# A change to a kernel

A Trainium2 kernel in Tile for eight cores. Each change is traced through the code before it is run; then its result is given, and at the end why.

## The inputs

From the reference program:

~~~python
D_MODEL = 2048
BATCH = 1
SEQ = 256
DEPTH = 1
CHUNK = 64
N_MEM = 256
RET_WIDTH = D_MODEL // 2
RET_HEADS = 8
RET_HEAD_DIM = RET_WIDTH // RET_HEADS
LRU_WIDTH = D_MODEL - RET_WIDTH
LRU_BLOCKS = 8
LRU_BLOCK_DIM = LRU_WIDTH // LRU_BLOCKS
CONV_WIDTH = 4
LRU_C = 8.0
IN_COLS = 4 * RET_WIDTH + 2 * LRU_WIDTH
XATTN_HEADS = 4
XATTN_HEAD_DIM = D_MODEL // XATTN_HEADS
PEER_HEADS = 8
PEER_N_KEYS = 128
PEER_N_EXPERTS = PEER_N_KEYS * PEER_N_KEYS
PEER_QUERY_DIM = 256
PEER_HALF = PEER_QUERY_DIM // 2
PEER_TOPK = 16
PEER_BLOCK = 128
ROPE_BASE = 10000.0
NORM_EPS = 1e-6
GN_EPS = 1e-5
kernel_name = 'hybrid_retention_rglru_peer_layer'
~~~

## The kernel

This version passes the check below. Parts that the changes do not touch are left out, as marked.

~~~python
import ml_dtypes
import numpy as np
import concourse.bass as bass
from concourse import mybir
F32 = mybir.dt.float32
BF = mybir.dt.bfloat16
FH = mybir.dt.float16
U32 = mybir.dt.uint32
AF = mybir.ActivationFunctionType
ALU = mybir.AluOpType
AX = mybir.AxisListType
KB = 1024
GROUPS = [list(range(8))]
def dump(nc, name, ap):
    pass
# ... lines 16 to 40 left out
def _tables():
# ... lines 42 to 46 left out
        same = (i[:, None] // 64) == (i[None, :] // 64)
# ... lines 48 to 58 left out
    idf = np.eye(128, dtype=np.float32)
    blk = (p[:, None] % 32 == p[None, :] % 32).astype(np.float32)
    f32c = np.concatenate([idf, blk], axis=1)
# ... lines 62 to 65 left out
    bfc = np.concatenate([idf, iota, sel.reshape(128, 64)], axis=1).astype(ml_dtypes.bfloat16)
    return dt, cs, f32c, bfc, idf.astype(np.float16)
def kernel(tc, ins, outs):
# ... lines 69 to 71 left out
    d_dt = nc.inline_tensor(dt_np, name="tab_decay")
    d_cs = nc.inline_tensor(cs_np, name="tab_cs")
    d_f32c = nc.inline_tensor(f32c_np, name="tab_f32c")
    d_bfc = nc.inline_tensor(bfc_np, name="tab_bfc")
    d_idh = nc.inline_tensor(idh_np, name="tab_idh")
    V, S, P, T, Y = nc.vector, nc.scalar, nc.gpsimd, nc.tensor, nc.sync
    pid_y = Y.partition_id()
    pid_v = V.partition_id()
# ... lines 80 to 86 stand in the diff
    ):
        def at(shape, dt, name, kb, sub=0):
            return big.tile(shape, dt, name=name, offset=kb * KB + sub)
        def w_(shape, dt, name):
            return wk.tile(shape, dt, name=name)
        def mm(shape, dt=F32):
            return mmp.tile(shape, dt, name="mm")
        def tp(shape, dt=BF):
# ... lines 95 to 203 stand in the diff
            ps = mm([128, 256])
            for dc in range(16):
# ... lines 206 to 214 stand in the diff
            V.tensor_tensor(r_[:], ps[:], csr[:, 0, :], ALU.mult)
            V.tensor_tensor(b_[0:64, :], ps[64:128, :], csr[64:128, 1, :], ALU.mult)
# ... lines 217 to 263 stand in the diff
        def allgather(dst, src, pat):
            with tc.collective(replica_groups=GROUPS, shared_outs=[dst], sems=1) as cc:
                (recv,) = cc.sems
                inc = cc.remote_dma_broadcast_einops(dst, src, remote_sem=recv, repeat=pat)
                cc.wait_inc(recv, inc, acquire=[dst])
        def alltoall(dst, src, pat, sizes=None):
            with tc.collective(replica_groups=GROUPS, shared_outs=[dst], sems=1) as cc:
# ... lines 271 to 376 stand in the diff
            T.transpose(ktp[:, c, :], knat[:, c, :], idb)
        V.tensor_copy(keysT[:], ktp[:])
        psr, psl = acc([128, 2, 256]), acc([128, 2, 256])
        for ct in range(2):
# ... lines 381 to 404 stand in the diff
            V.scalar_tensor_tensor(src2[:, 0:2, ct, 1, :], h1v, col("xattn_norm_g", ct), src2[:, 0:2, ct, 0, :], ALU.mult, ALU.subtract)
        V.tensor_copy(src2[:, 2:4], src2[:, 0:2])
# ... lines 407 to 434 stand in the diff
            T.matmul(scp[:], qpair[:, jc, 0, :], kpair[:, jc, 0, :], start=(jc == 0), stop=False)
            T.matmul(scp[:], qpair[:, jc, 0, :], kpair[:, jc, 1, :], start=False, stop=False)
            T.matmul(scp[:], qpair[:, jc, 1, :], kpair[:, jc, 0, :], start=False, stop=(jc == 3))
# ... lines 438 to 458 stand in the diff
        psw = acc([128, 2, 256])
        for ct in range(2):
            for j in range(16):
                hh, jc = j // 4, j % 4
                T.matmul(psw[:, ct, :], wxo[:, j, ct * 128:(ct + 1) * 128], og[:, 2 * hh:2 * hh + 2, jc * 128:(jc + 1) * 128],
                         start=(j == 0), stop=(j == 15))
# ... lines 465 to 489 stand in the diff
                ps = tp([128, 8, 128])
                for k in range(8):
                    dc = half * 8 + k
                    T.transpose(ps[:, k, :], us[:, dc * 128:(dc + 1) * 128], idb)
                if half == 0:
                    V.tensor_copy(ut[:, 0:8, :], ps[:])
                else:
                    S.copy(ut[:, 8:16, :], ps[:])
            uT.append(ut)
# ... lines 499 to 527 stand in the diff
                T.matmul(pss[:, t, c, :], pq[:, c, t * 128:(t + 1) * 128], keysT[:, c, :], start=True, stop=True)
        v1 = w_([128, 2, 2, 16], F32, "v1")
        ix = w_([128, 2, 2, 16], U32, "ix")
        ct_ = w_([128, 2, 16], F32, "ct_")
        cp = w_([128, 2, 16], U32, "cp")
        NEG = -1e30
        for t in range(2):
            sc = at([128, 2, 128], F32, "sc%d" % t, 136 + t)
            V.tensor_scalar(sc[:], pss[:, t], r3t[:, t:t + 1], None, ALU.mult)
            if t == 0:
                dump(nc, "sc0", sc[:])
# ... lines 539 to 546 left out
            V.tensor_tensor(cand[:], v1[:, t, 0, :].unsqueeze(2).to_broadcast([128, 16, 16]),
                            v1[:, t, 1, :].unsqueeze(1).to_broadcast([128, 16, 16]), ALU.add)
# ... lines 549 to 562 left out
        ixf = w_([128, 2, 2, 16], F32, "ixf")
        V.tensor_copy(ixf[:], ix[:])
        pij = w_([128, 2, 2, 16], U32, "pij")
        V.tensor_scalar(pij[:, 0], cp[:], 4, None, ALU.logical_shift_right)
        V.tensor_scalar(pij[:, 1], cp[:], 15, None, ALU.bitwise_and)
        pijf = w_([128, 2, 2, 16], F32, "pijf")
        V.tensor_copy(pijf[:], pij[:])
        for c in range(2):
            eq = at([128, 2, 16, 16], F32, "eq%d" % c, 136 + 2 * c)
            for t in range(2):
                V.tensor_tensor(eq[:, t], pijf[:, c, t, :].unsqueeze(2).to_broadcast([128, 16, 16]),
                                iota[:, 0:16].unsqueeze(1).to_broadcast([128, 16, 16]), ALU.is_equal)
                V.tensor_tensor(eq[:, t], eq[:, t], ixf[:, t, c, :].unsqueeze(1).to_broadcast([128, 16, 16]), ALU.mult)
                V.reduce_sum(vals[:, t, c, :], eq[:, t], axis=AX.X)
        dump(nc, "vals", vals[:])
        src5 = at([16, 3, 256], F32, "src5", 140)
        for t in range(2):
            p5 = mm([16, 3, 128])
            for v in range(3):
                T.transpose(p5[:, v, :], vals[:, t, v, :], idf)
            S.copy(src5[:, :, t * 128:(t + 1) * 128], p5[:])
# ... lines 584 to 590 stand in the diff
            for tt in range(4):
                t = t4 * 4 + tt
                oa = oh.tile([128, 128], BF, name="oa")
                ob = oh.tile([128, 128], BF, name="ob")
                V.tensor_scalar(oa[:], iota, t5[:, 0, t:t + 1], t5[:, 2, t:t + 1], ALU.is_equal, ALU.mult)
                V.tensor_scalar(ob[:], iota, t5[:, 1, t:t + 1], None, ALU.is_equal)
                T.matmul(ps[:, tt, :], ob[:], oa[:], start=True, stop=True)
            if t4 % 2 == 0:
# ... lines 599 to 613 stand in the diff
            S.activation(act[:, 2 * k2:2 * k2 + 2, :], ps[:], AF.Gelu_apprx_tanh)
        pw = at([128, 16, 256], BF, "pw", 136)
        for k in range(16):
            V.tensor_tensor(pw[:, k, :].rearrange("p (r t) -> p r t", r=8), act[:, k, :].rearrange("p (r t) -> p r t", r=8),
                            wr[:, :, k, :], ALU.mult)
        hpad = at([128, 2, 2048], BF, "hpad", 168)
        P.memset(hpad[:], 0.0)
        for t in range(2):
            hp = mm([128, 2, 128])
            for ct in range(2):
# ... lines 624 to 630 stand in the diff
            for t in range(2):
# ... lines 632 to 640 stand in the diff
                T.matmul(psf[32 * db:32 * db + 32, :], sel[:, 32 * t:32 * t + 32], r7s[t][:], start=(t == 0), stop=(t == 1))
# ... lines 642 to 648 stand in the diff
        allgather(y8[:], yo[:], "R p f -> S p R f")
        ov = out[0].rearrange("(t r q) (d f) -> d t q r f", t=2, r=8, d=4)
        for db in range(4):
            for t in range(2):
                p0 = db * 32 + t * 16
                (Y if t == 0 else S).dma_start(out=ov[db, t], in_=y8[p0:p0 + 16, :, :])
~~~

## The check

Each version is built for the chip and then run in the instruction-level simulator with its race detector on. The run must end, and the outputs must be finite and agree with the reference within bounds. A version can fail by a data race, a semaphore race, a deadlock, NaN or inf, wrong values, a read of memory that it has not written, or a refusal by the build. The simulator fills memory that was never written with NaN and refuses most reads of bytes that still belong to an earlier tile. Tile gives a tile its slot at its first write; tiles of one tag take their slots in the order in which the code first writes them, while other ready work may be reordered; a deadlock over slots is found when the kernel is built.

## Change 1, to the kernel above

~~~diff
--- before.py
+++ after.py
@@ -80,7 +80,7 @@
     with (
         tc.sbuf_pool(name="big", bufs=1) as big,
         tc.sbuf_pool(name="wk", bufs=1) as wk,
-        tc.sbuf_pool(name="oh", bufs=6) as oh,
+        tc.sbuf_pool(name="oh", bufs=4) as oh,
         tc.psum_pool(name="mm", bufs=4) as mmp,
         tc.psum_pool(name="tp", bufs=2) as tpp,
         tc.psum_pool(name="acc", bufs=2) as accp,
@@ -95,109 +95,149 @@
             return tpp.tile(shape, dt, name="tp")
         def acc(shape, dt=F32):
             return accp.tile(shape, dt, name="acc")
-        xnat = at([128, 2, 2048], BF, "xnat", 32)
-        for t in range(2):
-            Y.dma_start(out=xnat[:, t, :], in_=ins["x"][0, t * 128:(t + 1) * 128, :])
+        def loader(eng, tile3, src3, nsplit):
+            k = tile3.shape[1] // nsplit
+            for i in range(nsplit):
+                eng.dma_start(out=tile3[:, i * k:(i + 1) * k, :], in_=src3[:, i * k:(i + 1) * k, :])
+        xT = at([128, 16, 256], BF, "xT", 88)
+        mT = at([128, 16, 256], BF, "mT", 96)
+        for i in range(2):
+            Y.dma_start_transpose(out=xT[:, i * 8:i * 8 + 8, :], in_=ins["x"][0][:, i * 1024:(i + 1) * 1024])
         bfc = w_([128, 320], BF, "bfc")
-        Y.dma_start(out=bfc[:], in_=d_bfc[:, :])
+        S.dma_start(out=bfc[:], in_=d_bfc[:, :])
         idb, iota, sel = bfc[:, 0:128], bfc[:, 128:256], bfc[:, 256:320]
-        vec = at([48, 128], BF, "vec", 127)
-        V.memset(vec[:], 0.0)
+        vec = at([32, 128], BF, "vec", 127)
+        vec2 = at([16, 128], BF, "vec2", 127, 256)
         row_of = {}
-        r = 0
-        for nm, n in (("mix_norm_g", 16), ("mem_norm_g", 16), ("ret_gn_g", 1), ("conv_w", 4), ("conv_b", 1),
-                      ("b_rg", 1), ("b_ig", 1), ("lru_lambda", 1), ("lru_norm_g", 1), ("xattn_norm_g", 2), ("ffn_norm_g", 2)):
+        V.memset(vec2[:], 0.0)
+        def vload(nm, t, r, n, off):
             a = ins[nm]
-            if nm == "conv_w":
-                src = a[0]
-            elif nm in ("b_rg", "b_ig"):
-                src = a[0]
-            else:
-                src = a[0].rearrange("(k p) -> k p", p=128)
-            S.dma_start(out=vec[r:r + n, :], in_=src)
-            row_of[nm] = r
-            r += n
-        win = at([128, 16, 6, 128], BF, "win", 64)
+            src = a[0] if nm in ("conv_w", "b_rg", "b_ig") else a[0].rearrange("(k p) -> k p", p=128)
+            S.dma_start(out=t[r:r + n, :], in_=src)
+            row_of[nm] = off + r
+        vload("mix_norm_g", vec, 0, 16, 0)
+        vload("mem_norm_g", vec, 16, 16, 0)
+        win = at([128, 16, 6, 128], BF, "win", 0)
         wsrc = ins["w_in"][0].rearrange("(k p) (s h c) -> p k s h c", p=128, s=6, h=8)
         def load_win(s):
             Y.dma_start(out=win[:, :, s, :], in_=wsrc[:, :, s, bass.ds(pid_y, 1), :].rearrange("p k o c -> p k (o c)"))
+        f32c = w_([128, 256], F32, "f32c")
+        S.dma_start(out=f32c[:], in_=d_f32c[:, :])
+        idf, blk = f32c[:, 0:128], f32c[:, 128:256]
+        load_win(4)
+        r = 0
+        for nm, n in (("ret_gn_g", 1), ("conv_w", 4), ("conv_b", 1), ("b_rg", 1), ("b_ig", 1), ("lru_lambda", 1),
+                      ("lru_norm_g", 1), ("xattn_norm_g", 2), ("ffn_norm_g", 2)):
+            vload(nm, vec2, r, n, 32)
+            r += n
+        wrg = at([128, 2, 128], BF, "wrg", 126)
+        S.dma_start(out=wrg[:, 0, :], in_=ins["w_rg"][0, 0])
+        S.dma_start(out=wrg[:, 1, :], in_=ins["w_ig"][0, 0])
         load_win(0)
+        load_win(1)
         cs = at([128, 2, 256], F32, "cs", 120)
         Y.dma_start(out=cs[:], in_=d_cs[:, :, :])
         dtab = at([128, 2, 256], F32, "dtab", 122)
         Y.dma_start(out=dtab[:], in_=d_dt[bass.ds(pid_y, 1), :, :, :].rearrange("o p j i -> p (o j) i"))
-        f32c = w_([128, 256], F32, "f32c")
-        Y.dma_start(out=f32c[:], in_=d_f32c[:, :])
-        idf, blk = f32c[:, 0:128], f32c[:, 128:256]
+        for s in (2, 5, 3):
+            load_win(s)
+        for i in range(2):
+            Y.dma_start_transpose(out=mT[:, i * 8:i * 8 + 8, :], in_=ins["mem"][0][:, i * 1024:(i + 1) * 1024])
+        wxk = at([128, 16, 512], BF, "wxk", 104)
+        loader(Y, wxk, ins["w_xk"][0].rearrange("(k p) n -> p k n", p=128), 2)
+        wout = at([128, 16, 256], BF, "wout", 160)
+        loader(Y, wout, ins["w_out"][0].rearrange("(k p) n -> p k n", p=128), 2)
+        wxv = at([128, 16, 512], BF, "wxv", 128)
+        loader(Y, wxv, ins["w_xv"][0].rearrange("(k p) n -> p k n", p=128), 4)
         idh = w_([128, 128], FH, "idh")
         Y.dma_start(out=idh[:], in_=d_idh[:, :])
-        for s in (1, 2, 3):
-            load_win(s)
-        wrg = at([128, 2, 128], BF, "wrg", 126)
-        Y.dma_start(out=wrg[:, 0, :], in_=ins["w_rg"][0, 0])
-        Y.dma_start(out=wrg[:, 1, :], in_=ins["w_ig"][0, 0])
-        for s in (4, 5):
-            load_win(s)
-        xsl = at([128, 2, 256], BF, "xsl", 190)
-        for t in range(2):
-            Y.dma_start(out=xsl[:, t, :], in_=ins["x"][0, t * 128:(t + 1) * 128, bass.ds(pid_y * 256, 256)])
-        memnat = at([128, 2, 2048], BF, "memnat", 40)
-        for t in range(2):
-            Y.dma_start(out=memnat[:, t, :], in_=ins["mem"][0, t * 128:(t + 1) * 128, :])
-        wout = at([128, 16, 256], BF, "wout", 144)
-        Y.dma_start(out=wout[:], in_=ins["w_out"][0].rearrange("(k p) n -> p k n", p=128))
-        wxk = at([128, 16, 512], BF, "wxk", 104)
-        Y.dma_start(out=wxk[:], in_=ins["w_xk"][0].rearrange("(k p) n -> p k n", p=128))
-        wxv = at([128, 16, 512], BF, "wxv", 128)
-        Y.dma_start(out=wxv[:], in_=ins["w_xv"][0].rearrange("(k p) n -> p k n", p=128))
-        epst = w_([128, 2], F32, "epst")
-        V.memset(epst[:, 0:1], 1e-6)
-        V.memset(epst[:, 1:2], 1e-5)
+        wxq = at([128, 16, 512], BF, "wxq", 144)
+        loader(Y, wxq, ins["w_xq"][0].rearrange("(k p) n -> p k n", p=128), 4)
+        wxo = at([128, 16, 256], BF, "wxo", 168)
+        loader(Y, wxo, ins["w_xo"][0].rearrange("(k p) n -> p k n", p=128), 4)
         ones_bf = w_([128, 128], BF, "ones_bf")
         V.memset(ones_bf[:], 1.0)
         ones_f = w_([128, 128], F32, "ones_f")
         V.memset(ones_f[:], 1.0)
-        onem_f = w_([128, 128], F32, "onem_f")
-        V.memset(onem_f[:], 1.0 / 128)
-        vtp = tp([128, 48])
-        T.transpose(vtp[:], vec[:], idb[0:48, 0:48])
         vecT = w_([128, 48], F32, "vecT")
-        V.tensor_copy(vecT[:], vtp[:])
+        vtp = tp([128, 32])
+        T.transpose(vtp[:], vec[:], idb[0:32, 0:32])
+        V.tensor_copy(vecT[:, 0:32], vtp[:])
+        vtp2 = tp([128, 16])
+        T.transpose(vtp2[:], vec2[:], idb[0:16, 0:16])
+        V.tensor_copy(vecT[:, 32:48], vtp2[:])
         def col(nm, k=0):
             c = row_of[nm] + k
             return vecT[:, c:c + 1]
-        def rsqrt_(dst, src, scale, eps_col):
-            n = src.shape[0]
-            S.activation(dst, src, AF.Ln, bias=epst[0:n, eps_col:eps_col + 1], scale=scale)
-            S.activation(dst, dst, AF.Exp, scale=-0.5)
-        def transposed_pair(nat, hi, lo, gname, dtp, tag):
-            ss = acc([128, 256])
+        rs_n = [0]
+        def rsqrt_(dst, src, scale, eps):
+            n = src.shape[1]
+            rs_n[0] += 1
+            w = w_([128, 2], F32, "rsw%d" % rs_n[0])[:, 0:n]
+            t = w_([128, 2], F32, "rst%d" % rs_n[0])[:, 0:n]
+            yi = w_([128, 2], U32, "rsi%d" % rs_n[0])[:, 0:n]
+            y = yi.bitcast(F32)
+            V.tensor_scalar(w, src, scale, eps, ALU.mult, ALU.add)
+            V.tensor_scalar(yi, w.bitcast(U32), 1, None, ALU.logical_shift_right)
+            V.tensor_scalar(yi, yi, -1.0, float(0x5F3759DF), ALU.mult, ALU.add)
+            for it in range(3):
+                V.tensor_tensor(t, y, y, ALU.mult)
+                V.scalar_tensor_tensor(t, t, -0.5, w, ALU.mult, ALU.mult)
+                V.scalar_tensor_tensor(dst if it == 2 else y, t, 1.5, y, ALU.add, ALU.mult)
+        def row_bc(colt, dst, kb=186):
+            dg = at([128, 2, 128], F32, "dg%s" % colt.name, kb)
+            for t in range(2):
+                V.tensor_scalar(dg[:, t, :], idf, colt[:, t:t + 1], None, ALU.mult)
+            for t in range(2):
+                T.matmul(dst[:, t * 128:(t + 1) * 128], ones_f[:], dg[:, t, :], start=True, stop=True)
+        def split_pair(xt, hi, lo, sq, gname, tag):
+            pc = accp.tile([128, 2], F32, name="acc")
             for gq in range(4):
-                ps = tp([128, 4, 256])
+                g4 = slice(gq * 4, gq * 4 + 4)
+                if gq % 2 == 0:
+                    S.activation(sq[:, g4, :], xt[:, g4, :], AF.Square)
+                else:
+                    P.tensor_tensor(sq[:, g4, :], xt[:, g4, :], xt[:, g4, :], ALU.mult)
                 for k in range(4):
-                    for t in range(2):
-                        dc = gq * 4 + k
-                        T.transpose(ps[:, k, t * 128:(t + 1) * 128], nat[:, t, dc * 128:(dc + 1) * 128], idb)
-                sq = at([128, 4, 256], BF, "sqx%s%d" % (tag, gq), 2 * (gq % 2))
-                S.activation(sq[:], ps[:], AF.Square)
-                xg = at([128, 4, 256], F32, "xgx%s%d" % (tag, gq), 4 + 4 * (gq % 2))
-                r0 = row_of[gname] + gq * 4
-                V.tensor_tensor(xg[:], ps[:], vecT[:, r0:r0 + 4].unsqueeze(2).to_broadcast([128, 4, 256]), ALU.mult)
-                S.copy(hi[:, gq * 4:gq * 4 + 4, :], xg[:])
-                V.tensor_tensor(lo[:, gq * 4:gq * 4 + 4, :], xg[:], hi[:, gq * 4:gq * 4 + 4, :], ALU.subtract)
-                for k in range(4):
-                    T.matmul(ss[:], ones_bf[:], sq[:, k, :], start=(gq == 0 and k == 0), stop=(gq == 3 and k == 3))
-            rbc = at([128, 256], F32, tag + "_rbc", 191 if tag == "x" else 29)
-            rsqrt_(rbc[:], ss[:], 1.0 / 2048, 0)
-            pc = mm([128, 2])
+                    dc = gq * 4 + k
+                    c = row_of[gname] + dc
+                    g = vecT[:, c:c + 1]
+                    if k % 2 == 0:
+                        S.activation(hi[:, dc, :], xt[:, dc, :], AF.Copy, scale=g)
+                    else:
+                        V.tensor_scalar(hi[:, dc, :], xt[:, dc, :], g, None, ALU.mult)
+                    V.scalar_tensor_tensor(lo[:, dc, :], xt[:, dc, :], g, hi[:, dc, :], ALU.mult, ALU.subtract)
             for t in range(2):
-                T.matmul(pc[:, t:t + 1], rbc[0:1, t * 128:(t + 1) * 128], ones_f[0:1, 0:1], start=True, stop=True)
+                for dc in range(16):
+                    T.matmul(pc[:, t:t + 1], sq[:, dc, t * 128:(t + 1) * 128], ones_bf[:, 0:1], start=(dc == 0), stop=(dc == 15))
             rt = w_([128, 2], F32, tag + "_rt")
-            V.tensor_copy(rt[:], pc[:])
+            rsqrt_(rt[:], pc[:], 1.0 / 2048, 1e-6)
+            rbp = mm([128, 256])
+            row_bc(rt, rbp)
+            rbc = at([128, 256], F32, tag + "_rbc", 191) if tag == "x" else w_([128, 256], F32, tag + "_rbc")
+            V.tensor_copy(rbc[:], rbp[:])
             return rbc, rt
-        xh = at([128, 16, 256], BF, "xh", 88)
-        xl = at([128, 16, 256], BF, "xl", 96)
-        rx_bc, rx_t = transposed_pair(xnat, xh, xl, "mix_norm_g", BF, "x")
+        lam = w_([128, 6], F32, "lam")
+        S.activation(lam[:, 0:1], col("lru_lambda"), AF.Abs)
+        S.activation(lam[:, 1:2], lam[:, 0:1], AF.Exp, scale=-1.0)
+        S.activation(lam[:, 2:3], lam[:, 1:2], AF.Ln, bias=1.0)
+        V.tensor_scalar(lam[:, 3:4], col("lru_lambda"), 0.0, None, ALU.min)
+        V.tensor_tensor(lam[:, 4:5], lam[:, 3:4], lam[:, 2:3], ALU.subtract)
+        V.tensor_scalar(lam[:, 5:6], lam[:, 4:5], 4.0, None, ALU.mult)
+        c2 = lam[:, 5:6]
+        hb = w_([128, 2], F32, "hb")
+        V.tensor_scalar(hb[:, 0:1], col("b_rg"), 0.5, None, ALU.mult)
+        V.tensor_scalar(hb[:, 1:2], col("b_ig"), 0.5, None, ALU.mult)
+        gng = w_([128, 1], F32, "gng")
+        V.tensor_scalar(gng[:], col("ret_gn_g"), 0.5, None, ALU.mult)
+        g3s = w_([128, 2], F32, "g3s")
+        V.tensor_scalar(g3s[:], vecT[:, row_of["ffn_norm_g"]:row_of["ffn_norm_g"] + 2], 1.0 / 16, None, ALU.mult)
+        xh = at([128, 16, 256], BF, "xh", 24)
+        xl = at([128, 16, 256], BF, "xl", 32)
+        sqx = at([128, 16, 256], BF, "sqx", 184)
+        rx_bc, rx_t = split_pair(xT, xh, xl, sqx, "mix_norm_g", "x")
+        xown = at([128, 2, 256], BF, "xown", 190)
+        V.tensor_copy(xown[:], xT[:, bass.ds(pid_v * 2, 2), :])
         csr = at([128, 2, 256], F32, "csr", 124)
         V.tensor_tensor(csr[:], cs[:], rx_bc[:].unsqueeze(1).to_broadcast([128, 2, 256]), ALU.mult)
         def proj(s):
@@ -206,9 +246,8 @@
                 T.matmul(ps[:], win[:, dc, s, :], xh[:, dc, :], start=(dc == 0), stop=False)
                 T.matmul(ps[:], win[:, dc, s, :], xl[:, dc, :], start=False, stop=(dc == 15))
             return ps
-        F0 = 16
         def fw(shape, name, i):
-            return at(shape, F32, name, F0 + i)
+            return at(shape, F32, name, 56 + i if i < 8 else 72 + i)
         def rotary(ps, name, i):
             r_ = fw([128, 256], name, i)
             b_ = fw([128, 256], name + "b", i + 1)
@@ -217,47 +256,108 @@
             V.tensor_tensor(b_[64:128, :], ps[0:64, :], csr[0:64, 1, :], ALU.mult)
             V.tensor_tensor(r_[:], r_[:], b_[:], ALU.add)
             return r_
-        qr = rotary(proj(0), "qr", 0)
+        xps = proj(4)
+        xbp = fw([128, 260], "xbp", 12)
+        V.memset(xbp[:, 0:4], 0.0)
+        V.tensor_tensor(xbp[:, 4:260], xps[:], rx_bc[:], ALU.mult)
+        xc = fw([128, 256], "xc", 14)
+        V.tensor_scalar(xc[:], xbp[:, 1:257], col("conv_w", 0), col("conv_b"), ALU.mult, ALU.add)
+        for k in range(1, 4):
+            V.scalar_tensor_tensor(xc[:], xbp[:, 1 + k:257 + k], col("conv_w", k), xc[:], ALU.mult, ALU.add)
+        xcp = at([128, 2, 256], BF, "xcp", 185)
+        S.copy(xcp[:, 0, :], xc[:])
+        V.tensor_tensor(xcp[:, 1, :], xc[:], xcp[:, 0, :], ALU.subtract)
+        qps_ = proj(0)
+        th = []
+        for gi in range(2):
+            ps = mm([128, 256])
+            T.matmul(ps[:], wrg[:, gi, :], xcp[:, 0, :], start=True, stop=False)
+            T.matmul(ps[:], wrg[:, gi, :], xcp[:, 1, :], start=False, stop=True)
+            t_ = fw([128, 256], "th%d" % gi, 10 + gi)
+            S.activation(t_[:], ps[:], AF.Tanh, bias=hb[:, gi:gi + 1], scale=0.5)
+            th.append(t_)
+        qr = rotary(qps_, "qr", 0)
+        t2 = fw([128, 256], "t2", 8)
+        S.activation(t2[:], th[0][:], AF.Tanh, bias=c2, scale=c2)
+        aa = fw([128, 256], "aa", 9)
+        S.activation(aa[:], th[0][:], AF.Exp, bias=c2, scale=c2)
+        den = fw([128, 256], "den", 12)
+        V.tensor_scalar(den[:], t2[:], -1.0, 1.0, ALU.mult, ALU.add)
+        V.reciprocal(den[:], den[:])
+        V.scalar_tensor_tensor(t2[:], t2[:], -2.0, den[:], ALU.mult, ALU.mult)
+        V.tensor_scalar(t2[:], t2[:], 1e-18, None, ALU.max)
         kr = rotary(proj(1), "kr", 2)
-        dump(nc, "qr", qr[:])
+        S.activation(t2[:], t2[:], AF.Ln)
+        S.activation(t2[:], t2[:], AF.Exp, scale=0.5)
+        V.scalar_tensor_tensor(xc[:], th[1][:], 1.0, xc[:], ALU.add, ALU.mult)
+        V.scalar_tensor_tensor(xc[:], t2[:], 0.5, xc[:], ALU.mult, ALU.mult)
+        hs = fw([128, 256], "hs", 10)
+        V.tensor_tensor_scan(hs[:], aa[:], xc[:], 0.0, ALU.mult, ALU.add)
+        sps = mm([128, 2, 256])
+        T.matmul(sps[:, 0, :], kr[:, 0:128], qr[:], start=True, stop=True)
+        T.matmul(sps[:, 1, 128:256], kr[:, 128:256], qr[:, 128:256], start=True, stop=True)
+        sd = fw([128, 2, 256], "sd", 4)
+        V.tensor_tensor(sd[:, 0, :], sps[:, 0, :], dtab[:, 0, :], ALU.mult)
+        V.tensor_tensor(sd[:, 1, 128:256], sps[:, 1, 128:256], dtab[:, 1, 128:256], ALU.mult)
         vps = mm([128, 2, 128])
         for t in range(2):
             for dc in range(16):
                 T.matmul(vps[:, t, :], xh[:, dc, t * 128:(t + 1) * 128], win[:, dc, 2, :], start=(dc == 0), stop=False)
                 T.matmul(vps[:, t, :], xl[:, dc, t * 128:(t + 1) * 128], win[:, dc, 2, :], start=False, stop=(dc == 15))
-        vc = fw([128, 2, 128], "vc", 4)
+        vc = fw([128, 2, 128], "vc", 6)
         vsum = w_([128, 2], F32, "vsum")
         for t in range(2):
             S.activation(vc[:, t, :], vps[:, t, :], AF.Copy, scale=rx_t[:, t:t + 1], accum_out=vsum[:, t:t + 1])
         V.tensor_scalar(vsum[:], vsum[:], -1.0 / 128, None, ALU.mult)
         for t in range(2):
             V.tensor_scalar(vc[:, t, :], vc[:, t, :], vsum[:, t:t + 1], None, ALU.add)
-        sps = mm([128, 2, 256])
-        T.matmul(sps[:, 0, :], kr[:, 0:128], qr[:], start=True, stop=True)
-        T.matmul(sps[:, 1, 128:256], kr[:, 128:256], qr[:, 128:256], start=True, stop=True)
-        sd = fw([128, 2, 256], "sd", 6)
-        V.tensor_tensor(sd[:, 0, :], sps[:, 0, :], dtab[:, 0, :], ALU.mult)
-        V.tensor_tensor(sd[:, 1, 128:256], sps[:, 1, 128:256], dtab[:, 1, 128:256], ALU.mult)
+        yps = proj(5)
         ops = acc([128, 256])
         T.matmul(ops[:], vc[:, 0, :], sd[:, 0, :], start=True, stop=False)
         T.matmul(ops[:, 128:256], vc[:, 1, :], sd[:, 1, 128:256], start=False, stop=True)
+        gps = proj(3)
+        yb = fw([128, 256], "yb", 11)
+        V.tensor_tensor(yb[:], yps[:], rx_bc[:], ALU.mult)
+        y2 = fw([128, 256], "y2", 7)
+        S.activation(y2[:], yb[:], AF.Square)
+        V.tensor_scalar(y2[:], y2[:], 0.044715, 1.0, ALU.mult, ALU.add)
+        V.tensor_tensor(y2[:], y2[:], yb[:], ALU.mult)
+        S.activation(y2[:], y2[:], AF.Tanh, scale=0.7978845608028654)
+        V.scalar_tensor_tensor(yb[:], y2[:], 1.0, yb[:], ALU.add, ALU.mult)
+        V.scalar_tensor_tensor(hs[:], hs[:], 0.5, yb[:], ALU.mult, ALU.mult)
+        dump(nc, "ylru", hs[:])
+        ysq = at([128, 256], BF, "ysq", 188)
+        S.activation(ysq[:], hs[:], AF.Square)
+        V.tensor_scalar(hs[:], hs[:], col("lru_norm_g"), None, ALU.mult)
+        clru = at([128, 2, 256], BF, "clru", 187)
+        S.copy(clru[:, 0, :], hs[:])
+        V.tensor_tensor(clru[:, 1, :], hs[:], clru[:, 0, :], ALU.subtract)
+        def tok_sum(sqs, tile2, nt=2):
+            pr = mm([128, nt])
+            for t in range(nt):
+                for k, sq in enumerate(sqs):
+                    T.matmul(pr[:, t:t + 1], sq[:, t * 128:(t + 1) * 128], ones_bf[:, 0:1], start=(k == 0), stop=(k == len(sqs) - 1))
+            V.tensor_copy(tile2, pr[:])
+        row1 = w_([128, 2], F32, "row1")
+        tok_sum([ysq], row1[:])
         osq = fw([128, 256], "osq", 8)
         S.activation(osq[:], ops[:], AF.Square)
-        vps2 = mm([128, 256])
-        T.matmul(vps2[:], onem_f[:], osq[:], start=True, stop=True)
-        gps = proj(3)
-        gx = fw([128, 256], "gx", 9)
+        vr = mm([128, 2])
+        for t in range(2):
+            T.matmul(vr[:, t:t + 1], osq[:, t * 128:(t + 1) * 128], ones_f[:, 0:1], start=True, stop=True)
+        rg = w_([128, 2], F32, "rg")
+        rsqrt_(rg[:], vr[:], 1.0 / 128, 1e-5)
+        rgp = mm([128, 256])
+        row_bc(rg, rgp)
+        gx = fw([128, 256], "gx", 0)
         V.tensor_tensor(gx[:], gps[:], rx_bc[:], ALU.mult)
-        gth = fw([128, 256], "gth", 10)
+        gth = fw([128, 256], "gth", 1)
         S.activation(gth[:], gx[:], AF.Tanh, scale=0.5)
         V.scalar_tensor_tensor(gx[:], gth[:], 1.0, gx[:], ALU.add, ALU.mult)
-        gng = w_([128, 1], F32, "gng")
-        V.tensor_scalar(gng[:], col("ret_gn_g"), 0.5, None, ALU.mult)
-        grs = fw([128, 256], "grs", 11)
-        rsqrt_(grs[:], vps2[:], 1.0, 1)
+        grs = fw([128, 256], "grs", 9)
+        S.copy(grs[:], rgp[:])
         V.tensor_tensor(grs[:], ops[:], grs[:], ALU.mult)
         V.scalar_tensor_tensor(grs[:], grs[:], gng[:], gx[:], ALU.mult, ALU.mult)
-        dump(nc, "ret", grs[:])
         cret = at([128, 2, 256], BF, "cret", 184)
         S.copy(cret[:, 0, :], grs[:])
         V.tensor_tensor(cret[:, 1, :], grs[:], cret[:, 0, :], ALU.subtract)
@@ -271,106 +371,49 @@
                 (recv,) = cc.sems
                 inc = cc.remote_dma_broadcast_einops(dst, src, remote_sem=recv, rearrange=pat, sizes=sizes)
                 cc.wait_inc(recv, inc, acquire=[dst])
+        def exchange(items):
+            with tc.collective(replica_groups=GROUPS, shared_outs=[it[0] for it in items], sems=len(items)) as cc:
+                incs = []
+                for sem, (dst, src, kind, pat) in zip(cc.sems, items):
+                    incs.append(cc.remote_dma_broadcast_einops(dst, src, remote_sem=sem, **{kind: pat}))
+                for sem, inc, it in zip(cc.sems, incs, items):
+                    cc.wait_inc(sem, inc, acquire=[it[0]])
         gret = at([128, 8, 2, 256], BF, "gret", 64)
-        allgather(gret[:].rearrange("p r a b -> p r (a b)"), cret[:].rearrange("p a b -> p (a b)"), "R p f -> S p R f")
-        xps = proj(4)
-        xbp = fw([128, 260], "xbp", 12)
-        V.memset(xbp[:, 0:4], 0.0)
-        V.tensor_tensor(xbp[:, 4:260], xps[:], rx_bc[:], ALU.mult)
-        xc = fw([128, 256], "xc", 14)
-        V.tensor_scalar(xc[:], xbp[:, 1:257], col("conv_w", 0), col("conv_b"), ALU.mult, ALU.add)
-        for k in range(1, 4):
-            V.scalar_tensor_tensor(xc[:], xbp[:, 1 + k:257 + k], col("conv_w", k), xc[:], ALU.mult, ALU.add)
-        xcp = at([128, 2, 256], BF, "xcp", 185)
-        S.copy(xcp[:, 0, :], xc[:])
-        V.tensor_tensor(xcp[:, 1, :], xc[:], xcp[:, 0, :], ALU.subtract)
-        lam = w_([128, 6], F32, "lam")
-        S.activation(lam[:, 0:1], col("lru_lambda"), AF.Abs)
-        S.activation(lam[:, 1:2], lam[:, 0:1], AF.Exp, scale=-1.0)
-        S.activation(lam[:, 2:3], lam[:, 1:2], AF.Ln, bias=1.0)
-        V.tensor_scalar(lam[:, 3:4], col("lru_lambda"), 0.0, None, ALU.min)
-        V.tensor_tensor(lam[:, 4:5], lam[:, 3:4], lam[:, 2:3], ALU.subtract)
-        V.tensor_scalar(lam[:, 5:6], lam[:, 4:5], 4.0, None, ALU.mult)
-        c2 = lam[:, 5:6]
-        hb = w_([128, 2], F32, "hb")
-        V.tensor_scalar(hb[:, 0:1], col("b_rg"), 0.5, None, ALU.mult)
-        V.tensor_scalar(hb[:, 1:2], col("b_ig"), 0.5, None, ALU.mult)
-        th = []
-        for gi in range(2):
-            ps = mm([128, 256])
-            T.matmul(ps[:], wrg[:, gi, :], xcp[:, 0, :], start=True, stop=False)
-            T.matmul(ps[:], wrg[:, gi, :], xcp[:, 1, :], start=False, stop=True)
-            t_ = fw([128, 256], "th%d" % gi, gi)
-            S.activation(t_[:], ps[:], AF.Tanh, bias=hb[:, gi:gi + 1], scale=0.5)
-            th.append(t_)
-        t2 = fw([128, 256], "t2", 2)
-        S.activation(t2[:], th[0][:], AF.Tanh, bias=c2, scale=c2)
-        aa = fw([128, 256], "aa", 3)
-        S.activation(aa[:], th[0][:], AF.Exp, bias=c2, scale=c2)
-        den = fw([128, 256], "den", 4)
-        V.tensor_scalar(den[:], t2[:], -1.0, 1.0, ALU.mult, ALU.add)
-        V.reciprocal(den[:], den[:])
-        V.scalar_tensor_tensor(t2[:], t2[:], -2.0, den[:], ALU.mult, ALU.mult)
-        V.tensor_scalar(t2[:], t2[:], 1e-18, None, ALU.max)
-        yps = proj(5)
-        yb = fw([128, 256], "yb", 5)
-        V.tensor_tensor(yb[:], yps[:], rx_bc[:], ALU.mult)
-        y2 = fw([128, 256], "y2", 8)
-        P.tensor_tensor(y2[:], yb[:], yb[:], ALU.mult)
-        P.tensor_scalar(y2[:], y2[:], 0.044715, 1.0, ALU.mult, ALU.add)
-        P.tensor_tensor(y2[:], y2[:], yb[:], ALU.mult)
-        S.activation(y2[:], y2[:], AF.Tanh, scale=0.7978845608028654)
-        V.scalar_tensor_tensor(yb[:], y2[:], 1.0, yb[:], ALU.add, ALU.mult)
-        S.activation(t2[:], t2[:], AF.Ln)
-        S.activation(t2[:], t2[:], AF.Exp, scale=0.5)
-        V.scalar_tensor_tensor(xc[:], th[1][:], 1.0, xc[:], ALU.add, ALU.mult)
-        V.scalar_tensor_tensor(xc[:], t2[:], 0.5, xc[:], ALU.mult, ALU.mult)
-        hs = fw([128, 256], "hs", 9)
-        V.tensor_tensor_scan(hs[:], aa[:], xc[:], 0.0, ALU.mult, ALU.add)
-        V.scalar_tensor_tensor(hs[:], hs[:], 0.5, yb[:], ALU.mult, ALU.mult)
-        dump(nc, "ylru", hs[:])
-        ysq = at([128, 256], BF, "ysq", 188)
-        S.activation(ysq[:], hs[:], AF.Square)
-        rps = mm([1, 256])
-        T.matmul(rps[:], ones_bf[:, 0:1], ysq[:], start=True, stop=True)
-        row1 = at([1, 256], F32, "row1", 186)
-        V.tensor_copy(row1[:], rps[:])
-        V.tensor_scalar(hs[:], hs[:], col("lru_norm_g"), None, ALU.mult)
-        clru = at([128, 2, 256], BF, "clru", 187)
-        S.copy(clru[:, 0, :], hs[:])
-        V.tensor_tensor(clru[:, 1, :], hs[:], clru[:, 0, :], ALU.subtract)
         glru = at([128, 8, 2, 256], BF, "glru", 72)
-        allgather(glru[:].rearrange("p r a b -> p r (a b)"), clru[:].rearrange("p a b -> p (a b)"), "R p f -> S p R f")
-        grow1 = at([8, 256], F32, "grow1", 189)
-        allgather(grow1[:], row1[:], "R p f -> S (R p) f")
-        mh = at([128, 16, 256], FH, "mh", 48)
-        ml = at([128, 16, 256], FH, "ml", 56)
-        rm_bc, rm_t = transposed_pair(memnat, mh, ml, "mem_norm_g", FH, "m")
-        kpair = at([128, 4, 2, 256], BF, "kpair", 12)
+        grow1 = w_([128, 8, 2], F32, "grow1")
+        exchange([
+            (glru[:].rearrange("p r a b -> p r (a b)"), clru[:].rearrange("p a b -> p (a b)"), "repeat", "R p f -> S p R f"),
+            (grow1[:], row1[:], "repeat", "R p f -> S p R f"),
+            (gret[:].rearrange("p r a b -> p r (a b)"), cret[:].rearrange("p a b -> p (a b)"), "repeat", "R p f -> S p R f"),
+        ])
+        mh = at([128, 16, 256], FH, "mh", 40)
+        ml = at([128, 16, 256], FH, "ml", 48)
+        sqm = at([128, 16, 256], BF, "sqm", 176)
+        rm_bc, rm_t = split_pair(mT, mh, ml, sqm, "mem_norm_g", "m")
+        wpq = at([128, 16, 256], BF, "wpq", 176)
+        loader(Y, wpq, ins["peer_w_q"][0].rearrange("(k p) n -> p k n", p=128), 4)
+        knat = w_([128, 2, 128], BF, "knat")
+        Y.dma_start(out=knat[:], in_=ins["peer_sub_keys"][0, 0].rearrange("c k d -> k c d"))
+        gf = w_([128, 512], BF, "gf")
+        for db in range(4):
+            Y.dma_start(out=gf[32 * db:32 * db + 32, :], in_=ins["final_norm_g"][db * 512:(db + 1) * 512].partition_broadcast(32))
+        kpair = at([128, 4, 2, 256], BF, "kpair", 120)
         for jc in range(4):
-            ps = mm([128, 256])
+            ps = tp([128, 256], F32)
             for dc in range(16):
                 lw = wxk[:, dc, jc * 128:(jc + 1) * 128]
                 T.matmul(ps[:], lw, mh[:, dc, :], start=(dc == 0), stop=False)
                 T.matmul(ps[:], lw, ml[:, dc, :], start=False, stop=(dc == 15))
-            kf = at([128, 256], F32, "kf%d" % jc, 22 + jc % 2)
+            kf = at([128, 256], F32, "kf%d" % jc, 56 + jc % 2)
             V.tensor_tensor(kf[:], ps[:], rm_bc[:], ALU.mult)
             S.copy(kpair[:, jc, 0, :], kf[:])
             V.tensor_tensor(kpair[:, jc, 1, :], kf[:], kpair[:, jc, 0, :], ALU.subtract)
-        v16 = at([128, 2, 512], FH, "v16", 16)
-        for t in range(2):
-            ps = mm([128, 512])
+        v16 = at([128, 2, 512], FH, "v16", 124)
+        for t in range(2):
+            ps = tp([128, 512], F32)
             for dc in range(16):
                 T.matmul(ps[:], mh[:, dc, t * 128:(t + 1) * 128], wxv[:, dc, :], start=(dc == 0), stop=(dc == 15))
             S.activation(v16[:, t, :], ps[:], AF.Copy, scale=rm_t[:, t:t + 1])
-        wxq = at([128, 16, 512], BF, "wxq", 128)
-        Y.dma_start(out=wxq[:], in_=ins["w_xq"][0].rearrange("(k p) n -> p k n", p=128))
-        wxo = at([128, 16, 256], BF, "wxo", 152)
-        Y.dma_start(out=wxo[:], in_=ins["w_xo"][0].rearrange("(k p) n -> p k n", p=128))
-        wpq = at([128, 16, 256], BF, "wpq", 160)
-        Y.dma_start(out=wpq[:], in_=ins["peer_w_q"][0].rearrange("(k p) n -> p k n", p=128))
-        knat = w_([128, 2, 128], BF, "knat")
-        Y.dma_start(out=knat[:], in_=ins["peer_sub_keys"][0, 0].rearrange("c k d -> k c d"))
         keysT = w_([128, 2, 128], BF, "keysT")
         ktp = tp([128, 2, 128])
         for c in range(2):
@@ -381,24 +424,27 @@
             cs_ = slice(ct * 128, (ct + 1) * 128)
             for R in range(8):
                 for hl in range(2):
-                    T.matmul(psr[:, ct, :], wout[:, R, cs_], gret[:, R, hl, :], start=(R == 0 and hl == 0), stop=False)
-            for t in range(2):
-                T.matmul(psr[:, ct, t * 128:(t + 1) * 128], xsl[:, t, cs_], idb, start=False, stop=(t == 1))
+                    T.matmul(psl[:, ct, :], wout[:, 8 + R, cs_], glru[:, R, hl, :], start=(R == 0 and hl == 0), stop=(R == 7 and hl == 1))
         for ct in range(2):
             cs_ = slice(ct * 128, (ct + 1) * 128)
             for R in range(8):
                 for hl in range(2):
-                    T.matmul(psl[:, ct, :], wout[:, 8 + R, cs_], glru[:, R, hl, :], start=(R == 0 and hl == 0), stop=(R == 7 and hl == 1))
-        rl = mm([128, 256])
-        T.matmul(rl[:], ones_f[0:8, :], grow1[:], start=True, stop=True)
-        rlb = at([128, 256], F32, "rlb", 30)
-        rsqrt_(rlb[:], rl[:], 1.0 / 1024, 0)
+                    T.matmul(psr[:, ct, :], wout[:, R, cs_], gret[:, R, hl, :], start=(R == 0 and hl == 0), stop=False)
+            T.matmul(psr[:, ct, :], idb, xown[:, ct, :], start=False, stop=True)
+        gsum = w_([128, 2], F32, "gsum")
+        V.reduce_sum(gsum[:], grow1[:].rearrange("p r t -> p t r"), axis=AX.X)
+        rlt = w_([128, 2], F32, "rlt")
+        rsqrt_(rlt[:], gsum[:], 1.0 / 1024, 1e-6)
+        rlp = mm([128, 256])
+        row_bc(rlt, rlp)
+        rlb = at([128, 256], F32, "rlb", 58)
+        S.copy(rlb[:], rlp[:])
         h1 = w_([128, 2, 256], F32, "h1")
         V.tensor_tensor(h1[:], psl[:], rlb[:].unsqueeze(1).to_broadcast([128, 2, 256]), ALU.mult)
         V.tensor_tensor(h1[:], h1[:], psr[:], ALU.add)
         dump(nc, "h1", h1[:])
         src2 = at([128, 8, 2, 2, 128], BF, "src2", 88)
-        hsq = at([128, 2, 256], BF, "hsq", 31)
+        hsq = at([128, 2, 256], BF, "hsq", 59)
         for ct in range(2):
             h1v = h1[:, ct, :].rearrange("p (h t) -> p h t", h=2)
             S.activation(src2[:, 0:2, ct, 0, :], h1v, AF.Copy, scale=col("xattn_norm_g", ct))
@@ -407,28 +453,31 @@
         P.tensor_copy(src2[:, 4:6], src2[:, 0:2])
         V.tensor_copy(src2[:, 6:8], src2[:, 0:2])
         S.activation(hsq[:], h1[:], AF.Square)
-        rps = mm([1, 256])
-        for ct in range(2):
-            T.matmul(rps[:], ones_bf[:, 0:1], hsq[:, ct, :], start=(ct == 0), stop=(ct == 1))
-        row2 = at([1, 4, 256], F32, "row2", 18)
-        V.tensor_copy(row2[:], rps[:].unsqueeze(1).to_broadcast([1, 4, 256]))
+        row2 = w_([128, 4, 2], F32, "row2")
+        rp2 = mm([128, 2])
+        for t in range(2):
+            for ct in range(2):
+                T.matmul(rp2[:, t:t + 1], hsq[:, ct, t * 128:(t + 1) * 128], ones_bf[:, 0:1], start=(ct == 0), stop=(ct == 1))
+        V.tensor_copy(row2[:], rp2[:].unsqueeze(1).to_broadcast([128, 4, 2]))
         g2 = at([128, 8, 2, 2, 128], BF, "g2", 80)
-        alltoall(g2[:].rearrange("p r a b t -> p r (a b t)"), src2[:].rearrange("p s a b t -> p s (a b t)"), "R p S f -> S p R f")
-        grow2 = at([8, 128], F32, "grow2", 127, 512)
-        alltoall(grow2[:], row2[:].rearrange("p a (h t) -> p (a h) t", h=2), "R p S f -> S (R p) f")
+        grow2 = w_([128, 8, 1], F32, "grow2")
+        exchange([
+            (g2[:].rearrange("p r a b t -> p r (a b t)"), src2[:].rearrange("p s a b t -> p s (a b t)"), "rearrange", "R p S f -> S p R f"),
+            (grow2[:], row2[:].rearrange("p a (h f) -> p (a h) f", f=1), "rearrange", "R p S f -> S p R f"),
+        ])
         qps = acc([128, 4, 128])
         for jc in range(4):
             for k in range(16):
                 for hl in range(2):
                     T.matmul(qps[:, jc, :], wxq[:, k, jc * 128:(jc + 1) * 128], g2[:, k // 2, k % 2, hl, :],
                              start=(k == 0 and hl == 0), stop=(k == 15 and hl == 1))
-        qpair = at([128, 4, 2, 128], BF, "qpair", 24)
+        qpair = at([128, 4, 2, 128], BF, "qpair", 106)
         S.copy(qpair[:, :, 0, :], qps[:])
         V.tensor_tensor(qpair[:, :, 1, :], qps[:], qpair[:, :, 0, :], ALU.subtract)
-        ss2 = mm([128, 1])
-        T.matmul(ss2[:], grow2[:], ones_f[0:8, 0:1], start=True, stop=True)
+        ss2 = w_([128, 1], F32, "ss2")
+        V.reduce_sum(ss2[:], grow2[:].rearrange("p r f -> p f r"), axis=AX.X)
         r2 = w_([128, 1], F32, "r2")
-        rsqrt_(r2[:], ss2[:], 1.0 / 2048, 0)
+        rsqrt_(r2[:], ss2[:], 1.0 / 2048, 1e-6)
         V.tensor_scalar(r2[:], r2[:], 512.0**-0.5, None, ALU.mult)
         scp = mm([128, 256])
         for jc in range(4):
@@ -438,21 +487,21 @@
         sm = w_([128, 4], F32, "sm")
         V.reduce_max(sm[:, 0:1], scp[:], axis=AX.X)
         V.scalar_tensor_tensor(sm[:, 1:2], sm[:, 0:1], -1.0, r2[:], ALU.mult, ALU.mult)
-        pe_ = at([128, 256], F32, "pe_", 26)
+        pe_ = at([128, 256], F32, "pe_", 108)
         S.activation(pe_[:], scp[:], AF.Exp, bias=sm[:, 1:2], scale=r2[:], accum_out=sm[:, 2:3])
         V.reciprocal(sm[:, 3:4], sm[:, 2:3])
-        p16 = at([128, 256], FH, "p16", 28)
+        p16 = at([128, 256], FH, "p16", 110)
         V.tensor_scalar(p16[:], pe_[:], sm[:, 3:4], None, ALU.mult)
         ptp = tp([128, 2, 128], FH)
         for c in range(2):
             T.transpose(ptp[:, c, :], p16[:, c * 128:(c + 1) * 128], idh[:])
-        pT = at([128, 2, 128], FH, "pT", 28, 512)
+        pT = at([128, 2, 128], FH, "pT", 110, 512)
         V.tensor_copy(pT[:], ptp[:])
         ops2 = mm([128, 4, 128])
         for jc in range(4):
             for c in range(2):
                 T.matmul(ops2[:, jc, :], v16[:, c, jc * 128:(jc + 1) * 128], pT[:, c, :], start=(c == 0), stop=(c == 1))
-        o16 = at([128, 512], FH, "o16", 27)
+        o16 = at([128, 512], FH, "o16", 109)
         S.copy(o16[:], ops2[:].rearrange("p a b -> p (a b)"))
         og = at([128, 8, 512], FH, "og", 96)
         allgather(og[:], o16[:], "R p f -> S p R f")
@@ -465,25 +514,22 @@
         h2 = w_([128, 2, 256], F32, "h2")
         V.tensor_tensor(h2[:], psw[:], h1[:], ALU.add)
         dump(nc, "h2", h2[:])
-        g3s = w_([128, 2], F32, "g3s")
-        V.tensor_scalar(g3s[:], vecT[:, row_of["ffn_norm_g"]:row_of["ffn_norm_g"] + 2], 1.0 / 16, None, ALU.mult)
-        src4 = at([128, 2, 256], FH, "src4", 144)
+        src4 = at([128, 2, 256], FH, "src4", 160)
         for ct in range(2):
             V.tensor_scalar(src4[:, ct, :], h2[:, ct, :], g3s[:, ct:ct + 1], None, ALU.mult)
-        hsq2 = at([128, 2, 256], BF, "hsq2", 31)
+        hsq2 = at([128, 2, 256], BF, "hsq2", 166)
         S.activation(hsq2[:], h2[:], AF.Square)
-        rps = mm([1, 256])
-        for ct in range(2):
-            T.matmul(rps[:], ones_bf[:, 0:1], hsq2[:, ct, :], start=(ct == 0), stop=(ct == 1))
-        row3 = at([1, 256], F32, "row3", 145)
-        V.tensor_copy(row3[:], rps[:])
-        xr = at([128, 8, 2, 256], FH, "xr", 176)
-        allgather(xr[:].rearrange("p r a t -> p r (a t)"), src4[:].rearrange("p a t -> p (a t)"), "R p f -> S p R f")
-        grow3 = at([8, 256], F32, "grow3", 146)
-        allgather(grow3[:], row3[:], "R p f -> S (R p) f")
+        row3 = w_([128, 2], F32, "row3")
+        tok_sum([hsq2[:, 0, :], hsq2[:, 1, :]], row3[:])
+        xr = at([128, 8, 2, 256], FH, "xr", 184)
+        grow3 = w_([128, 8, 2], F32, "grow3")
+        exchange([
+            (xr[:].rearrange("p r a t -> p r (a t)"), src4[:].rearrange("p a t -> p (a t)"), "repeat", "R p f -> S p R f"),
+            (grow3[:], row3[:], "repeat", "R p f -> S p R f"),
+        ])
         uT = []
         for ec in range(16):
-            us = big.tile([128, 2048], BF, name="us%d" % ec, offset=(168 + 4 * (ec % 2)) * KB)
+            us = big.tile([128, 2048], BF, name="us%d" % ec, offset=(64 + 4 * (ec % 4)) * KB)
             Y.dma_start(out=us[:], in_=ins["peer_u"][0, ec * 128:(ec + 1) * 128, :])
             ut = at([128, 16, 128], BF, "uT%d" % ec, 4 * ec)
             for half in range(2):
@@ -499,29 +545,24 @@
         vsb = []
         for db in range(4):
             vt = at([128, 16, 512], BF, "v%d" % db, 64 + 16 * db)
-            Y.dma_start(out=vt[:], in_=ins["peer_v"][0].rearrange("(k p) n -> p k n", p=128)[:, :, db * 512:(db + 1) * 512])
+            loader(Y, vt, ins["peer_v"][0].rearrange("(k p) n -> p k n", p=128)[:, :, db * 512:(db + 1) * 512], 4)
             vsb.append(vt)
-        gf = w_([128, 512], BF, "gf")
-        for db in range(4):
-            Y.dma_start(out=gf[32 * db:32 * db + 32, :], in_=ins["final_norm_g"][db * 512:(db + 1) * 512].partition_broadcast(32))
         pqs = acc([128, 2, 256])
         for c in range(2):
             for k in range(16):
                 T.matmul(pqs[:, c, :], wpq[:, k, c * 128:(c + 1) * 128], xr[:, k // 2, k % 2, :], start=(k == 0), stop=(k == 15))
-        pq = at([128, 2, 256], FH, "pq", 147)
+        pq = at([128, 2, 256], FH, "pq", 163)
         S.copy(pq[:, 0, :], pqs[:, 0, :])
         V.tensor_copy(pq[:, 1, :], pqs[:, 1, :])
-        ss3 = mm([128, 256])
-        T.matmul(ss3[:], ones_f[0:8, :], grow3[:], start=True, stop=True)
-        r3b = at([128, 256], F32, "r3b", 148)
-        rsqrt_(r3b[:], ss3[:], 1.0 / 2048, 0)
-        r3h = at([128, 256], FH, "r3h", 149)
-        V.tensor_scalar(r3h[:], r3b[:], 16.0, None, ALU.mult)
-        pc = mm([128, 2])
-        for t in range(2):
-            T.matmul(pc[:, t:t + 1], r3b[0:1, t * 128:(t + 1) * 128], ones_f[0:1, 0:1], start=True, stop=True)
+        g3sum = w_([128, 2], F32, "g3sum")
+        V.reduce_sum(g3sum[:], grow3[:].rearrange("p r t -> p t r"), axis=AX.X)
         r3t = w_([128, 2], F32, "r3t")
-        V.tensor_scalar(r3t[:], pc[:], 16.0, None, ALU.mult)
+        rsqrt_(r3t[:], g3sum[:], 1.0 / 2048, 1e-6)
+        V.tensor_scalar(r3t[:], r3t[:], 16.0, None, ALU.mult)
+        r3p = mm([128, 256])
+        row_bc(r3t, r3p, 167)
+        r3h = at([128, 256], FH, "r3h", 165)
+        S.copy(r3h[:], r3p[:])
         pss = acc([128, 2, 2, 128])
         for t in range(2):
             for c in range(2):
@@ -584,7 +625,7 @@
         t5 = w_([128, 3, 32], F32, "t5")
         alltoall(t5[:], src5[:], "R r v (S t) -> S (R r) v t")
         dump(nc, "t5", t5[:])
-        wsr = at([128, 8, 16, 32], BF, "wsr", 152)
+        wsr = at([128, 8, 16, 32], BF, "wsr", 160)
         wsv = wsr[:].rearrange("p s k t -> p t (s k)")
         for t4 in range(8):
             ps = mm([128, 4, 128])
@@ -599,15 +640,15 @@
                 S.copy(wsv[:, t4 * 4:t4 * 4 + 4, :], ps[:])
             else:
                 V.tensor_copy(wsv[:, t4 * 4:t4 * 4 + 4, :], ps[:])
-        wr = at([128, 8, 16, 32], BF, "wr", 144)
+        wr = at([128, 8, 16, 32], BF, "wr", 152)
         alltoall(wr[:].rearrange("p r k t -> p r (k t)"), wsr[:].rearrange("p s k t -> p s (k t)"), "R p S f -> S p R f")
-        xs = at([128, 16, 256], FH, "xs", 184)
+        xs = at([128, 16, 256], FH, "xs", 144)
         for gq in range(4):
             V.tensor_tensor(xs[:, gq * 4:gq * 4 + 4, :], xr[:, gq * 2:gq * 2 + 2].rearrange("p r a t -> p (r a) t"),
                             r3h[:].unsqueeze(1).to_broadcast([128, 4, 256]), ALU.mult)
         act = at([128, 16, 256], BF, "act", 128)
         for k2 in range(8):
-            ps = mm([128, 2, 256])
+            ps = acc([128, 2, 256])
             for kk in range(2):
                 for dc in range(16):
                     T.matmul(ps[:, kk, :], uT[2 * k2 + kk][:, dc, :], xs[:, dc, :], start=(dc == 0), stop=(dc == 15))
@@ -624,7 +665,7 @@
                 T.transpose(hp[:, ct, :], h2[:, ct, t * 128:(t + 1) * 128], idf)
             V.tensor_copy(hpad[:, t, bass.ds(pid_v * 256, 256)], hp[:].rearrange("p a b -> p (a b)"))
         psf = acc([128, 512])
-        fsq = at([128, 512], F32, "fsq", 144)
+        fsq = at([128, 512], F32, "fsq", 152)
         fss = w_([128, 3], F32, "fss")
         for db in range(4):
             r7s = []
@@ -632,9 +673,9 @@
                 ps = mm([128, 512])
                 for k in range(16):
                     T.matmul(ps[:], pw[:, k, t * 128:(t + 1) * 128], vsb[db][:, k, :], start=(k == 0), stop=(k == 15))
-                s7 = at([128, 512], BF, "s7_%d_%d" % (db, t), 160 + db * 2 + t)
+                s7 = at([128, 512], BF, "s7_%d_%d" % (db, t), 176 + db * 2 + t)
                 V.tensor_tensor(s7[:], ps[:], hpad[:, t, db * 512:(db + 1) * 512], ALU.add)
-                r7 = at([128, 512], BF, "r7_%d_%d" % (db, t), 176 + db * 2 + t)
+                r7 = at([128, 512], BF, "r7_%d_%d" % (db, t), 184 + db * 2 + t)
                 alltoall(r7[:], s7[:], "R (S t) f -> S (R t) f")
                 r7s.append(r7)
             for t in range(2):
@@ -642,7 +683,7 @@
             S.activation(fsq[32 * db:32 * db + 32, :], psf[32 * db:32 * db + 32, :], AF.Square, accum_out=fss[32 * db:32 * db + 32, 0:1])
         fs2 = mm([128, 1])
         T.matmul(fs2[:], blk, fss[:, 0:1], start=True, stop=True)
-        rsqrt_(fss[:, 1:2], fs2[:], 1.0 / 2048, 0)
+        rsqrt_(fss[:, 1:2], fs2[:], 1.0 / 2048, 1e-6)
         yo = at([128, 512], BF, "yo", 128)
         V.scalar_tensor_tensor(yo[:], psf[:], fss[:, 1:2], gf[:], ALU.mult, ALU.mult)
         y8 = at([128, 8, 512], BF, "y8", 0)
~~~

### Trace

1. Inventory, in diff order.
   - `oh` drops from 6 to 4 buffers.
   - x and mem arrive by `dma_start_transpose` into `xT` (88 KiB) and `mT` (96). `vec` splits into 32 rows and 16 rows.
   - `win` moves to 0 and the weights to 104–176, with split loads.
   - `rsqrt_` becomes integer arithmetic on V. `row_bc` and `split_pair` are new. `xown` replaces `xsl`.
   - `fw` maps to 56–63 and 80–87. The LRU and retention blocks interleave.
   - `exchange` sends several items on one semaphore each. `row*`/`grow*` become token-per-partition tiles.
   - K/V products use tag `tp`; the `act` products use tag `acc`.
   - The tail offsets move: `src4` 160, `pq` 163, `r3h` 165, `wsr` 160, `wr` 152, `xs` 144, `s7` 176, `r7` 184, `xr` 184.

2. Space. `big` still ends at 192 KiB, which leaves about 16,220 bytes of about 208 KiB. With tiles rounded to 32 bytes, the printed `wk` tiles now sum as follows: constants and `vecT` 2880, the 21 `rsw/rst/rsi` tiles 672, `x_rt`/`m_rt` 64, `m_rbc` 1024, five small tiles from `lam` to `vsum` 160, `row1`/`rg`/`grow1` 128, `knat`/`gf`/`keysT` 2048, `gsum`/`rlt` 64, `h1` and `h2` 4096, `row2` to `sm` 160, `row3` to `r3t` 160, the top-k tiles 1536, `vals` and `t5` 768, `fss` 32. That is 13792. `oh` holds 4 × 2 × 256 = 2048, for a sum of 15840 and about 380 spare. Lines 539–562 may hold a few more small tiles; the printed part fits.

3. Front loads. `xT`, 16·256·2 = 8 KiB, is 88–96; `mT` is 96–104; `wxk` 104–120; `cs`, `dtab`, `csr` 120–126; `wrg` 126–126.5; `vec` 127 and `vec2` 127.25, 256 bytes each. None overlap. Both transposes are on Y, so there is a single transposing stream, and the data are 2-byte. The skill's DMA page warns of two streams, which do not exist here. A partition count of 128 satisfies the multiple of 16. The element order wanted is feature `k*128+p` at `[p,k,:]`; the printed lines do not show the builder's handling of the three-dimensional output, so a residual doubt stays.

4. Is every row of `vec` and `vec2` written? `vec` gets rows 0–15 and 16–31. `vec2` is memset, then gets 1+4+1+1+1+1+1+2+2 = 14 rows. `row_of` adds 32, and `vecT[:, 32:48]` receives the second transpose. The indices agree.

5. `split_pair`, x. `sqx` fills 184–192. `pc[:, t]` accumulates 16 matmuls for t=0, stops, then starts t=1 in the same bank. The skill's PSUM page says a start clears bits, not data, and group 0 is already complete, so its sum stands. `dgx_rt` (186), `rbc` (191) and `xown` (190) overlap `sqx`. The first two depend on `pc`, and `xown` can take its bytes only at the release of `sqx`. No matmul reads `sqx` afterwards.

6. `rsqrt_`. The shift is on U32 bits. `yi*-1.0 + 0x5F3759DF` runs in fp32 and loses low bits of the seed; the result stays positive and converts to U32. Three Newton trips compute `t=y*y`, `t=-0.5*t*w`, `(t+1.5)*y`; trip 2 writes `dst`. The relative error is near fp32 rounding. `src` may be PSUM (`pc`, `vr`, `fs2`): one PSUM input, legal on V. For `fs2`, n=1 slices match.

7. `row_bc` forms `ones_f.T @ diag(col)`, giving column j the value `col[j]` on every partition. The t halves write disjoint columns as complete groups. The names `dgx_rt`, `dgrg`, `dgm_rt`, `dgrlt`, `dgr3t` are distinct.

8. `fw` slots by hand. `qr` 56, `qrb` 57, `kr` 58, `krb` 59, `sd` 60–62, `vc` 62, `y2` 63, `t2` 80, `aa` 81, `th0` 82, `th1` 83, `xbp` 84 to 85 plus 16 bytes, `xc` 86. `den` reuses 84 after `xc` has read `xbp`. `hs` reuses 82 after `t2` and `aa` have read `th[0]`. `yb` reuses 83 after `th[1]` was used. `osq` reuses 80 and `grs` 81 after the scan. Every reuse follows its last reader in code.

9. Tag `mm`, four slots. Order: `rbp`, `xps`, `qps_`, gate 0, gate 1, `proj(1)`, `sps`, `vps`, `yps`, `gps`, `pr`, `vr`, `rgp`. `qps_` is held across both gates, but gate 1 needs only `rbp`, freed by the copy to `rbc`. `gps` is held across `pr`, `vr` and `rgp`; these take the slots of `sps`, `vps` and `yps`, whose readers need nothing later. No cycle. Tag `acc`, two slots: `pc`, `ops`, `pc`(m), `psl`, `psr`, then `qps`. First writes put `psl` ahead of `psr`, which is consistent with the matmul order, and both free at `h1`.

10. `psr` now adds `idb` times `xown[:, ct, :]`. `xown` is `xT[:, 2·pid+ct, :]`, features by tokens, the same residual as the transposed `xsl`. Group ct=0 stops before ct=1 starts.

11. `exchange`. Three sends carry three semaphores, each waited with its own `inc` and its own `acquire`. No wait can be met by another item's arrival. `grow1` is `[128,8,2]`, reduced over r to `[128,2]`, matching `1.0/1024`. For step two, destination S=(a h) gets `rp2[:, h]`; `src2` index s also carries half s%2. They agree.

12. Middle offsets. `kpair` 120–124 replaces `cs`/`dtab`, `v16` 124–126 replaces `csr`, `qpair` to `pT` lie in 106–111 over the finished `wxk`, `og` 96–104 over `mT`, `g2` 80–88, `src2` 88–96 over `xT`. `us` tiles rotate through 64–80 over `gret`/`glru`; `v0` follows them on Y. All predecessors have earlier last uses.

13. Suspicion: `wsr` is 8·16·32·2 = 8 KiB at 160–168, while `r3h` lies at 165–165.5 and is read by `xs`, which the code places after `wsr` and after `alltoall(wr…)`. Does this deadlock? `wsr` takes its slot at its first write, so that copy must wait for the release of `r3h`, meaning the four `xs` products. Those need `xr`, `r3h` and bytes 144–152, last held by `wxq` as far as printed lines show. None needs `wsr`, `wr`, `t5` or a PSUM slot. With t4=0..3 filling the four `mm` slots and their copies blocked, the `xs` products are still ready on V and may be moved ahead. `wsr` then proceeds. It is an ordering constraint, not a cycle, and the data of `r3h` are read before overwriting.

14. The `act` loop on `acc`: eight tiles of one bank, two slots, each freed by its Gelu; `psf` comes after. `xs` 144–152 is separate from `act` 128–136, `pw` 136–144 and `wr` 152–160. `fsq` at 152 follows `wr`.

15. Tail. `hpad` 168–176 is over `wxo`, `s7` 176–184 over `wpq`, `r7` 184–192 over `xr`, whose readers are `pqs` and `xs`. `s7` and `r7` each use offsets 0–7 KiB for db·2+t from 0 to 7. No collision.

16. Weighing. No certain fault emerged. The riskiest new access is the first write of `wsr` over live `r3h`; it is closed by the `xs` line needing only `xr`, `r3h` and the bytes at 144. Residual risks are unseen `wk` tiles against about 380 spare bytes and the three-dimensional transpose output. The forecast is a pass, with a deadlock at step 13 or a refusal as the alternatives.

Verdict before the run: it passes the check (chance of passing: 73 in 100).

### Result

The version passed the check.

## Why change 1 passed

A near version deadlocked:

~~~text
concourse.bass_interp.DeadlockException: Deadlock detected!
Tile tp_850 (needed by I-851, InstMatmult from kernel.py::405) is waiting for a slot of tag 'tp' (without tag= or offset=, a tile's tag is its name) of pool 'tp' (bufs=2); all of that tag's slots are held by tp_776, tp_813.
Tile sqx_216 (needed by I-227, InstTensorTensor from kernel.py::207) is waiting for a slot of tag 'offset=147456 bytes=8192 bufs=1 align_bytes=32' of pool 'big' (bufs=1); live tiles on the bytes of that tag's free slots: wxq_167.
[cut]
~~~

From that version to this one:

~~~diff
--- before.py
+++ after.py
@@ -156,11 +156,4 @@
         wxo = at([128, 16, 256], BF, "wxo", 168)
         loader(Y, wxo, ins["w_xo"][0].rearrange("(k p) n -> p k n", p=128), 4)
-        wpq = at([128, 16, 256], BF, "wpq", 176)
-        loader(Y, wpq, ins["peer_w_q"][0].rearrange("(k p) n -> p k n", p=128), 4)
-        knat = w_([128, 2, 128], BF, "knat")
-        Y.dma_start(out=knat[:], in_=ins["peer_sub_keys"][0, 0].rearrange("c k d -> k c d"))
-        gf = w_([128, 512], BF, "gf")
-        for db in range(4):
-            Y.dma_start(out=gf[32 * db:32 * db + 32, :], in_=ins["final_norm_g"][db * 512:(db + 1) * 512].partition_broadcast(32))
         ones_bf = w_([128, 128], BF, "ones_bf")
         V.memset(ones_bf[:], 1.0)
@@ -242,5 +235,5 @@
         xh = at([128, 16, 256], BF, "xh", 24)
         xl = at([128, 16, 256], BF, "xl", 32)
-        sqx = at([128, 16, 256], BF, "sqx", 144)
+        sqx = at([128, 16, 256], BF, "sqx", 184)
         rx_bc, rx_t = split_pair(xT, xh, xl, sqx, "mix_norm_g", "x")
         xown = at([128, 2, 256], BF, "xown", 190)
@@ -396,6 +389,13 @@
         mh = at([128, 16, 256], FH, "mh", 40)
         ml = at([128, 16, 256], FH, "ml", 48)
-        sqm = at([128, 16, 256], BF, "sqm", 168)
+        sqm = at([128, 16, 256], BF, "sqm", 176)
         rm_bc, rm_t = split_pair(mT, mh, ml, sqm, "mem_norm_g", "m")
+        wpq = at([128, 16, 256], BF, "wpq", 176)
+        loader(Y, wpq, ins["peer_w_q"][0].rearrange("(k p) n -> p k n", p=128), 4)
+        knat = w_([128, 2, 128], BF, "knat")
+        Y.dma_start(out=knat[:], in_=ins["peer_sub_keys"][0, 0].rearrange("c k d -> k c d"))
+        gf = w_([128, 512], BF, "gf")
+        for db in range(4):
+            Y.dma_start(out=gf[32 * db:32 * db + 32, :], in_=ins["final_norm_g"][db * 512:(db + 1) * 512].partition_broadcast(32))
         kpair = at([128, 4, 2, 256], BF, "kpair", 120)
         for jc in range(4):
~~~

The place where the near version broke is the squared-input scratch of `split_pair`. Weights are prefetched on `Y` early, so each loaded tile holds its bytes until its last reader. The check states the rule: a tile takes its slot at its first write. A later tile on those bytes waits for release.

In the near version `sqx` was at 144. The message names it waiting on `live tiles on the bytes`: `wxq_167`. The code closes the circle: `wxq` is read by the `qps` matmuls, which need `g2`, `h1`, `rx_bc`, and `rx_bc` needs `sqx`.

This version writes `sqx = at([128, 16, 256], BF, "sqx", 184)`, bytes 184–192, where no earlier printed tile lies. `xown`, `dgx_rt` and `x_rbc` there come later.

By the same rule `sqm` at 168 sat on `wxo`, whose reader `psw` needs `og`, hence `kpair` and `rm_bc`. Now `sqm` is at 176, and the `wpq` load stands after `split_pair(mT, ...)`, so `wpq` waits for `sqm` and not the reverse. These two cycles were not run separately. The `tp_850` line is likely a consequence: two K-product tiles held because `kf` needs `rm_bc`.

The deadlock is found at build, so no program reaches a chip.

The trace in hindsight. The outcome was reached with a gap: step 5 places `sqx` at 184–192 and checks only the tiles that come after it, not what an earlier prefetch held, and step 12 asserts "All predecessors have earlier last uses" without walking `sqm` against `wpq` at 176. Step 16 names `wsr` over `r3h` as the riskiest access; the near run broke elsewhere, at `sqx` over `wxq`. Step 13's reasoning is consistent with the pass.

The recount of step 2 holds at 13792 + 2048 = 15840, about 380 spare, but lines 539–562, with the declaration of `vals`, are left out of the print, so it rested partly on a guess. The pass settles that the space fits and that the build accepts the transposing load in step 3 with right values.

To carry over. When weight loads are hoisted above scratch tiles at fixed offsets, check for each scratch tile that no earlier-written tile on its bytes has a last reader depending on that scratch.
